# A change to a kernel

A Trainium2 kernel in Tile. Each change is traced through the code before it is run; then its result is given, and at the end why.

## The inputs

From the reference program:

~~~python
D_MODEL = 1024
BATCH = 1
SEQ = 256
DEPTH = 1
ATT_HEADS = 8
ATT_KV_HEADS = 2
ATT_HEAD_DIM = 64
ATT_GROUP = ATT_HEADS // ATT_KV_HEADS
WINDOW = 128
BLOCK = 128
ML_HEADS = 4
ML_HEAD_DIM = 128
ML_CHUNK = 64
CONV_WIDTH = 4
MEM_LEN = 256
X_HEADS = 4
X_HEAD_DIM = 128
N_GROUPS = 4
EXPERTS_PER_GROUP = 8
N_EXPERTS = N_GROUPS * EXPERTS_PER_GROUP
TOP_K = 2
D_EXPERT = 512
MOE_BLOCK = 128
EPS = 1e-6
ATT_Q = ATT_HEADS * ATT_HEAD_DIM
ATT_KV = ATT_KV_HEADS * ATT_HEAD_DIM
ML_W = ML_HEADS * ML_HEAD_DIM
MIX_WIDTH = ATT_Q + ML_W
IN_SPLITS = [ATT_Q, ATT_KV, ATT_KV, 2 * ML_W, ML_W, ML_W, 2 * ML_HEADS]
IN_COLS = sum(IN_SPLITS)
IN_OFFSETS = [int(v) for v in np.cumsum(IN_SPLITS)[:-1]]
DEPTH_2 = 2
N_MIXERS = 4
D_FF = 2816
REL_BUCKETS = 32
REL_MAX_DIST = 2048
REL_HEADS = 8
A_HEADS = 8
A_HEAD_DIM = D_MODEL // A_HEADS
IDX_HEADS = 8
IDX_DIM = 64
TOPK_MAX = 256
Q_BLOCK = 128
A_IN = 3 * D_MODEL + IDX_HEADS * IDX_DIM + IDX_DIM + IDX_HEADS
B_CHUNK = 128
B_GROUPS = 8
def setup_inputs(seed=0):
    out = dict(first_inputs(seed))
    for name, value in second_inputs(seed + 1).items():
        if name != "x":
            out[name + "_2"] = value
    return out
def setup_inputs(seed=0):
    import zlib
    import numpy as np
    out = dict(_drawn_inputs(seed))
    spreads = {}
    factors = {'norm_cross': 8.0,
     'norm_mem': 4.162,
     'b_router_group': 16.131,
     'b_router_expert': 4.452,
     'b_b_in_2': 4.06,
     'b_ln_g_2': 3.416,
     'b_ln_b_2': 8.0,
     'norm_ffn': 3.106,
     'b_b_sp_2': 3.334}
    for name, (base, spread) in spreads.items():
        noise = np.random.default_rng([zlib.crc32(name.encode()), seed]).standard_normal(out[name].shape)
        drawn = base * np.exp(spread * noise) if base else spread * noise
        out[name] = __import__('jax').numpy.asarray(drawn.astype(out[name].dtype))
    for name, factor in factors.items():
        out[name] = (out[name] * factor).astype(out[name].dtype)
    return out
~~~

## The kernel

This version passes the check below. Parts that the changes do not touch are left out, as marked.

~~~python
import math
from contextlib import ExitStack
import numpy as np
import concourse.bass as bass
import concourse.tile as tile
from concourse import mybir
F32 = mybir.dt.float32
F32R = mybir.dt.float32r
I32 = mybir.dt.int32
AF = mybir.ActivationFunctionType
ALU = mybir.AluOpType
AX = mybir.AxisListType
PSUM = bass.MemoryType.PSUM
DRAM = bass.MemoryType.DRAM
P = 128
S = 256
NT = 2
D = 1024
KD = 8
# ... lines 20 to 27 left out
NE = 32
DE = 512
CAP = 42
EPB = 3
NB = (NE + EPB - 1) // EPB
# ... lines 33 to 101 left out
def weight_plan(io, stages):
# ... lines 103 to 106 left out
        for kp in range(2):
# ... lines 108 to 116 left out
    def o(w, K):
        starts.update(range(len(plan), len(plan) + FINE_O))
        for half in range(2):
            for k0 in range(0, K, 4):
                kk = min(4, K - k0)
# ... lines 122 to 127 left out
    for s in stages:
# ... lines 129 to 144 left out
        elif s == "moe":
            first = len(plan)
# ... lines 147 to 178 left out
class Net:
    def __init__(self, ctx, tc, io, plan):
        self.tc, self.nc, self.io = tc, tc.nc, io
# ... lines 182 to 184 left out
        self.nrm, self.nxt, self.after = None, None, None
        plan, self.starts, self.experts = plan
        self.plan, self.at, self.prepared, self.fetched, self.raws, self.done = plan, 0, 0, 0, {}, {}
        self.cp = ctx.enter_context(tc.tile_pool(name="cst", bufs=1))
        self.rawp, self.live = [ctx.enter_context(tc.tile_pool(name="raw", bufs=R_RAW))], [0, 0]
        self.whp = ctx.enter_context(tc.tile_pool(name="wh", bufs=R_W))
        self.wlp = ctx.enter_context(tc.tile_pool(name="wl", bufs=R_W))
        self.xtp = ctx.enter_context(tc.tile_pool(name="xt", bufs=1))
        self.sm = ctx.enter_context(tc.tile_pool(name="sm", bufs=2))
# ... lines 194 to 225 left out
    def ptr(self):
        return self.ps.tile([P, 512], F32, name=self.n("ptr"), tag="tr", bufs=2)
    def pmi(self):
        return self.ps.tile([P, 512], F32, name=self.n("pmi"), tag="mi", bufs=2)
    def t(self, pool, shape, tag, bufs=1, dt=F32):
        return pool.tile(list(shape), dt, name=self.n(tag), tag=tag, bufs=bufs)
    def bcast(self, dst, row):
        self.nc.gpsimd.dma_start(dst, bass.AP(tensor=row.tensor, offset=row.offset,
                                              ap=[[0, P]] + [list(a) for a in row.ap]))
    def fetch(self, i):
        kk, n, parts, _ = self.plan[i]
        q = 0 if self.live[0] < R_RAW else 1
        self.live[q] += 1
        raw = self.rawp[q].tile([P, 2048], F32, name=self.n("raw"), tag="raw")
        r = raw[:, :kk * n].rearrange("p (k n) -> p k n", k=kk)
        for src, off, cols in parts:
            self.nc.sync.dma_start(r[:, :, off:off + cols], src.rearrange("(k p) n -> p k n", p=P))
        self.raws[i] = q, r
    def prepare(self, i):
        kk, n, _, pair = self.plan[i]
        q, raw = self.raws.pop(i)
        self.live[q] -= 1
        hi = self.whp.tile([P, 2048], F32R, name=self.n("wh"), tag="wh")
        lo = self.wlp.tile([P, 2048], F32R, name=self.n("wl"), tag="wl")
# ... lines 250 to 265 left out
    def piece(self, kk, n):
        i = self.at
        self.at += 1
        assert self.plan[i][:2] == (kk, n), (i, self.plan[i][:2], kk, n)
        self.ahead(i)
        return self.done.pop(i)
# ... lines 272 to 283 left out
    def mm3(self, ps, ah, al, bh, bl, start, stop):
        mm = self.nc.tensor.matmul
        mm(ps, ah, bh, start=start, stop=False)
        mm(ps, ah, bl, start=False, stop=False)
        mm(ps, al, bh, start=False, stop=stop)
    def split(self, hi, lo, src):
        self.nc.scalar.copy(hi, src)
        self.nc.vector.tensor_tensor(lo, src, hi.bitcast(F32), ALU.subtract)
    def rsqrt(self, v):
        nc = self.nc
        sh = list(v.shape)
        def tl(tag, dt=F32):
            return self.sm.tile(sh, dt, name=self.n(tag), tag=tag, bufs=2)
# ... lines 297 to 310 left out
        o = self.sm.tile(sh, F32, name=self.n("rs_o"), tag="rs_o", bufs=3)
        nc.vector.scalar_tensor_tensor(o, q, 1.5 * 0.375, y, op0=ALU.add, op1=ALU.mult)
        return o
    def stats(self, x, ss, col, w=512):
        for t in range(NT):
            junk = self.sm.tile([P, 512], F32, name=self.n("junk"), tag="junk", bufs=1)
            self.nc.scalar.activation(junk[:, :w], x[:, t], AF.Square, accum_out=ss[:, t, col:col + 1])
    def rstd(self, ss, n, ncol=2):
        nc = self.nc
        v = self.sm.tile([P, NT], F32, name=self.n("rv"), tag="rv", bufs=2)
        if ncol == 2:
            nc.vector.tensor_tensor(v, ss[:, :, 0], ss[:, :, 1], ALU.add)
            src = v
        else:
            src = ss[:, :, 0]
        nc.vector.tensor_scalar(v, src, 1.0 / n, EPS, op0=ALU.mult, op1=ALU.add)
        return self.rsqrt(v)
    def transp(self, src, k0, hi, lo, d0, nk, g=None):
        nc = self.nc
        for k in range(nk):
            pt = self.ptr()[:, :S]
            for t in range(NT):
                nc.tensor.transpose(pt[:, t * P:(t + 1) * P], src[:, t, (k0 + k) * P:(k0 + k + 1) * P], self.ident)
            if g is None:
                self.split(hi[:, d0 + k], lo[:, d0 + k], pt)
            else:
                gc = self.g(g[0], g[1], k) if isinstance(g, tuple) else g[:, k:k + 1]
                nc.scalar.activation(hi[:, d0 + k], pt, AF.Copy, scale=gc)
                nc.vector.scalar_tensor_tensor(lo[:, d0 + k], pt, gc, hi[:, d0 + k].bitcast(F32),
                                               op0=ALU.mult, op1=ALU.subtract)
    def xt(self, pool=None, bufs=1):
        pool = pool or self.xtp
        return (pool.tile([P, KD, S], F32R, name=self.n("xh"), tag="xh", bufs=bufs),
                pool.tile([P, KD, S], F32R, name=self.n("xl"), tag="xl", bufs=bufs))
    def b8(self, pool):
        return pool.tile([P, 2048], F32, name=self.n("b8"), tag="b8", bufs=4)
    def b4(self, pool, n=1024):
        return pool.tile([P, 1024], F32, name=self.n("b4"), tag="b4", bufs=8)[:, :n]
    def norm_half(self, half):
        name, off = self.nxt
        if half == 0:
            self.nrm = self.xt() + (self.t(self.sm, [P, NT, 2], "ss", 2),)
        hi, lo, ss = self.nrm
        k0 = half * 4
        if name == "norm_ffn":
            xT = hi.bitcast(F32)
            for k in range(k0, k0 + 4):
                pt = self.ptr()[:, :S]
                for t in range(NT):
                    self.nc.tensor.transpose(pt[:, t * P:(t + 1) * P], self.x[:, t, k * P:(k + 1) * P], self.ident)
                if k % 2 == 0:
                    self.nc.scalar.activation(xT[:, k], pt, AF.Copy, scale=self.g(name, 0, k))
# ... lines 363 to 368 left out
        else:
            self.transp(self.x, k0, hi, lo, k0, 4, (name, off + k0))
        self.stats(self.x[:, :, half * 512:half * 512 + 512], ss, half)
        if half == 1:
            self.nrm = (hi, lo, self.rstd(ss, D))
    def norm_T(self, name, off):
        if self.nrm is None:
            self.nxt = (name, off)
            for half in range(2):
                self.norm_half(half)
        assert self.nxt == (name, off)
        out, self.nrm, self.nxt = self.nrm, None, self.after
        return out
    def rows_of(self, pool, rstd):
        nc = self.nc
        dg = self.t(pool, [P, NT, P], "rdg")
        for t in range(NT):
            nc.vector.tensor_scalar(dg[:, t], self.ident, rstd[:, t:t + 1], None, op0=ALU.mult)
        pr = self.pmi()[:, :S]
        nc.tensor.matmul(pr, self.ones, dg.rearrange("p t s -> p (t s)"), start=True, stop=True)
# ... lines 389 to 413 stand in the diff
        nc.vector.tensor_tensor(v, v, r1, ALU.mult)
        nc.vector.tensor_tensor(v, v, r1, ALU.mult)
        nc.vector.tensor_scalar(v, v, 1.0 / D, EPS, op0=ALU.mult, op1=ALU.add)
# ... lines 417 to 426 stand in the diff
        for kp in range(2):
            wh, wl = self.piece(4, n)
            for k in range(4):
                kk = kp * 4 + k
                for t in range(NT):
                    tt = slice(t * P, t * P + P)
                    self.mm3(acc[t][:, :n], xt[0][:, kk, tt], xt[1][:, kk, tt], wh[:, k], wl[:, k],
                             kk == 0, kk == KD - 1)
            if mid and kp == 0:
# ... lines 436 to 438 left out
    def projB(self, xt, evac, n=256):
        wh, wl = self.piece(KD, n)
        for j in range(n // P):
            cs = slice(j * P, j * P + P)
            ps = self.acc()[:, :S]
            for k in range(KD):
                self.mm3(ps, wh[:, k, cs], wl[:, k, cs], xt[0][:, k], xt[1][:, k], k == 0, k == KD - 1)
            evac(j, ps)
    def outproj(self, hi, lo, K, scale, mid=None, end=None):
        nc = self.nc
        for half in range(2):
            cs = slice(half * 512, half * 512 + 512)
            acc = [self.acc() for _ in range(NT)]
            def step(k, t, wh, wl):
                tt = slice(t * P, t * P + P)
                self.mm3(acc[t], hi[:, k, tt], lo[:, k, tt], wh, wl, k == 0, k == K - 1)
            def add(t):
                nc.vector.scalar_tensor_tensor(self.x[:, t, cs], acc[t], scale, self.x[:, t, cs],
                                               op0=ALU.mult, op1=ALU.add)
            stop = K
            if end and half == 1:
                stop = 4 * (-(-K // 4) - R_W)
            for k0 in range(0, stop, 4):
                kk = min(4, K - k0)
                wh, wl = self.piece(kk, 512)
                for k in range(kk):
                    for t in range(NT):
                        step(k0 + k, t, wh[:, k], wl[:, k])
                    if half == 0 and mid and k0 + k == 3:
                        mid()
                    if half == 1 and self.nxt and k0 + k == max(K // 2 - 1, 2):
                        self.norm_half(0)
            if stop < K:
                w = [self.piece(min(4, K - k0), 512) for k0 in range(stop, K, 4)]
                for t in range(NT):
                    for k in range(stop, K):
                        wh, wl = w[(k - stop) // 4]
                        step(k, t, wh[:, k % 4], wl[:, k % 4])
                    add(t)
                    end(half, t)
            else:
                for t in range(NT):
                    add(t)
                    if end:
                        end(half, t)
        if self.nxt:
            self.norm_half(1)
    def final_norm(self, pool, row, out):
        nc = self.nc
        gb = self.t(pool, [P, D], "gb")
        self.bcast(gb, row)
        y = self.t(pool, [P, NT, D], "y")
        ss = self.t(self.sm, [P, NT, 2], "ss", 2)
        def end(half, t):
            cs = slice(half * 512, half * 512 + 512)
            junk = self.sm.tile([P, 512], F32, name=self.n("junk"), tag="junk", bufs=1)
            nc.scalar.activation(junk, self.x[:, t, cs], AF.Square, accum_out=ss[:, t, half:half + 1])
            nc.vector.tensor_tensor(y[:, t, cs], self.x[:, t, cs], gb[:, cs], ALU.mult)
            if half == 0:
                return
            v = self.t(self.sm, [P, 1], "fv", 2)
            nc.vector.tensor_tensor(v, ss[:, t, 0:1], ss[:, t, 1:2], ALU.add)
            nc.vector.tensor_scalar(v, v, 1.0 / D, EPS, op0=ALU.mult, op1=ALU.add)
            r = self.rsqrt(v)
            nc.scalar.activation(y[:, t, 0:512], y[:, t, 0:512], AF.Copy, scale=r)
            nc.vector.tensor_scalar(y[:, t, 512:], y[:, t, 512:], r, None, op0=ALU.mult)
            nc.scalar.dma_start(out[t * P:(t + 1) * P, 0:512], y[:, t, 0:512])
            nc.sync.dma_start(out[t * P:(t + 1) * P, 512:], y[:, t, 512:])
# ... lines 507 to 513 stand in the diff
            hlo = self.t(pool, [P, KF, S], "hlo", 1, F32R)
            rel = self.rel_rows(pool, dp) if dp else None
            turn = None
            for jt in range(DFF // 256):
                if jt == 3 and rel:
                    rel()
                hn = self.t(pool, [P, NT, 256], "hn", 2)
                def evac(t, ps):
                    sg = self.t(pool, [P, 256], "sg", 2)
                    nc.scalar.activation(sg, ps[:, :256], AF.Silu, scale=rstd[:, t:t + 1])
                    nc.vector.scalar_tensor_tensor(hn[:, t], ps[:, 256:], rstd[:, t:t + 1], sg,
                                                   op0=ALU.mult, op1=ALU.mult)
                self.projA((hi, lo), 512, evac, turn)
                def turn(hn=hn, jt=jt):
                    pt = self.ptr()
# ... lines 529 to 534 left out
            self.outproj(hhi, hlo, KF, 0.5, turn, self.final_norm(pool, *last) if last else None)
    def mix(self):
        nc, io = self.nc, self.io
        with self.tc.tile_pool(name="mix", bufs=1) as pool:
            hi, lo, rstd = self.norm_T("norm_mix", 0)
            xt = (hi, lo)
            rB = self.rows_of(pool, rstd)
# ... lines 542 to 545 left out
            nc.vector.tensor_scalar(r8, rstd, 0.125, None, op0=ALU.mult)
# ... lines 547 to 549 left out
            for b in range(2):
                self.projB(xt, lambda j, ps, b=b: nc.scalar.copy(qT[:, 2 * b + j], ps))
# ... lines 552 to 556 left out
            self.projB(xt, evkv)
# ... lines 558 to 560 left out
            pv = self.ptr()
            for t in range(NT):
                nc.tensor.transpose(pv[:, t * P:(t + 1) * P], vT[:, t * P:(t + 1) * P], self.ident)
            for t in range(NT):
                nc.scalar.activation(va[:, t], pv[:, t * P:(t + 1) * P], AF.Copy, scale=rstd[:, t:t + 1])
# ... lines 566 to 568 left out
            ssa = self.t(self.sm, [P, NT, 2], "ss", 2)
            self.stats(att, ssa, 0)
            ra = self.rstd(ssa, 512, 1)
# ... lines 572 to 574 left out
            self.projB(xt, lambda j, ps: nc.scalar.copy(gT, ps), n=P)
            gt = self.t(pool, [P, NT, 8], "gt")
            gp = self.ptr()[:, :S].rearrange("p (t n) -> p t n", t=NT)
            for t in range(NT):
                nc.tensor.transpose(gp[:, t], gT[:, t * P:(t + 1) * P], self.ident)
            for t in range(NT):
                nc.vector.scalar_tensor_tensor(gt[:, t], gp[:, t, P - 8:], rstd[:, t:t + 1], self.bg, op0=ALU.mult,
# ... lines 582 to 584 left out
            for b in range(4):
                self.projB(xt, lambda j, ps, b=b: nc.vector.tensor_tensor(xp[:, 2 * b + j], ps, rB, ALU.mult))
            ssm = self.t(self.sm, [P, NT, 2], "ss", 2)
            for half in range(2):
                self.stats(m[:, :, half * 512:half * 512 + 512], ssm, half)
            rm = self.rstd(ssm, D)
            for t in range(NT):
                nc.vector.tensor_scalar(m[:, t], m[:, t], rm[:, t:t + 1], None, op0=ALU.mult)
            self.memT = self.xt(self.keep)
            self.transp(m, 0, self.memT[0], self.memT[1], 0, KD, ("norm_mem", 0))
            ml = self.mlstm_gates(pool, gt)
            for c in range(8):
                cv = self.t(pool, [P, S], "cv", 2)
                nc.scalar.activation(cv, xp[:, c], AF.Identity, scale=self.g("conv_w", 24, c),
# ... lines 599 to 604 left out
                nc.scalar.activation(th, cv, AF.Tanh, scale=0.5)
# ... lines 606 to 609 left out
            self.projA(xt, 512, lambda t, ps: nc.scalar.activation(vm[:, t], ps, AF.Copy, scale=rstd[:, t:t + 1]))
            hr = self.t(pool, [P, NT], "hr")
            nc.vector.tensor_scalar(hr, rstd, 0.5, None, op0=ALU.mult)
            self.projA(xt, 512, lambda t, ps: nc.scalar.activation(so[:, t], ps, AF.Tanh, scale=hr[:, t:t + 1]))
# ... lines 614 to 670 left out
    def mlstm_gates(self, pool, gt):
# ... lines 672 to 678 left out
        nc.scalar.activation(e, e, AF.Exp, scale=-1.0)
# ... lines 680 to 722 left out
        nc.scalar.activation(em, em, AF.Exp, scale=-1.0)
# ... lines 724 to 742 left out
    def mlstm_out(self, pool, ml, vm, so):
# ... lines 744 to 765 left out
        for b in range(NT):
            sq = self.t(self.sm, [P, 512], "junk", 1)
# ... lines 768 to 776 left out
    def cross(self):
        nc, io = self.nc, self.io
        hi, lo, rstd = self.norm_T("norm_cross", 0)
        with self.tc.tile_pool(name="cross", bufs=1) as pool:
            qT = self.t(pool, [P, 4, S], "xq")
            for b in range(2):
                self.projB((hi, lo), lambda j, ps, b=b: nc.vector.tensor_copy(qT[:, 2 * b + j], ps))
            sc = self.t(pool, [P, NT], "xsc")
            nc.vector.tensor_scalar(sc, rstd, 1.0 / math.sqrt(128.0), None, op0=ALU.mult)
# ... lines 786 to 791 left out
            for t in range(NT):
# ... lines 793 to 795 left out
                for h0 in range(0, 4, 2):
# ... lines 797 to 803 left out
                    for i in range(2):
                        h = h0 + i
                        nc.scalar.activation(p[:, h], pv[:, i], AF.Exp, bias=mx[:, h:h + 1], scale=sc[:, t:t + 1],
# ... lines 807 to 811 left out
                for c in range(2):
                    pt = self.ptr()
                    for h in range(4):
                        nc.tensor.transpose(pt[:, h * P:(h + 1) * P], p[:, h, c * P:(c + 1) * P], self.ident)
                    v = pt.rearrange("p (h s) -> p h s", h=4)
                    (nc.scalar.copy if c == 0 else nc.vector.tensor_copy)(pT[:, c, :, t * P:(t + 1) * P], v)
            self.projA(self.memT, 512, lambda t, ps: nc.scalar.copy(mv[:, t], ps))
            for h in range(4):
                po = self.pmi()[:, :S]
                for c in range(2):
# ... lines 822 to 828 stand in the diff
            mv = self.v
            base, m3, rb = mv["base"], mv["m3"], mv["rb"]
            g4, g32 = mv["g4"], mv["g32"]
            esel = self.t(pool, [P, NB, NE], "esel")
            nc.gpsimd.dma_start(esel, io["c_esel"].rearrange("p (b e) -> p b e", b=NB))
            iota = self.t(pool, [P, S], "iota")
            nc.gpsimd.iota(iota, pattern=[[1, S]], base=0, channel_multiplier=0,
                           allow_small_or_imprecise_dtypes=True)
            xT, _, rstd = self.norm_T("norm_ffn", 0)
# ... lines 838 to 840 left out
            lp = self.ptr()[:, :72].rearrange("p (t n) -> p t n", t=NT)
            for t in range(NT):
                nc.tensor.transpose(lp[:, t], lT[:, t * P:(t + 1) * P], self.ident[:36, :36])
            xsh = self.t(pool, [P, NT, D], "xsh", 1, F32R)
            xsl = self.t(pool, [P, NT, D], "xsl", 1, F32R)
            for t in range(NT):
                xs = self.t(pool, [P, D], "xs", 1)
                nc.scalar.activation(xs, self.x[:, t], AF.Copy, scale=rstd[:, t:t + 1])
                nc.scalar.copy(xsh[:, t], xs)
                nc.gpsimd.tensor_tensor(xsl[:, t], xs, xsh[:, t].bitcast(F32), ALU.subtract)
# ... lines 851 to 855 left out
            for t in range(NT):
                nc.vector.scalar_tensor_tensor(lg[:, t], lp[:, t], rstd[:, t:t + 1], rb, op0=ALU.mult, op1=ALU.add)
            gl, el = lg[:, :, 0:4], lg[:, :, 4:36]
            def first(v, mx, idx, n, tag):
# ... lines 860 to 869 left out
            gi = least(first(gl, [gm[:, t:t + 1] for t in range(NT)], g4, 4, "rg"), "rgi")
            off = rt("roff", 4)
            for t in range(NT):
                nc.vector.tensor_scalar(off[:, t], g4, gi[:, t:t + 1], 1.0, op0=ALU.is_equal, op1=ALU.subtract)
            me = rt("rme", NE)
            nc.vector.scalar_tensor_tensor(me.rearrange("p t (g e) -> p t g e", g=4),
                                           off[:, :, :, None].to_broadcast([P, NT, 4, 8]), -NEG,
# ... lines 877 to 880 left out
            q1 = first(me, [m8[:, t, 0:1] for t in range(NT)], g32, NE, "r1")
            q2 = first(me, [m8[:, t, 1:2] for t in range(NT)], g32, NE, "r2")
# ... lines 883 to 886 left out
            A = self.t(pool, [P, NT, NE], "rA", 1, F32R)
            G, A1, A2 = rt("rG", NE), rt("rA1", NE), rt("rA2", NE)
# ... lines 889 to 895 left out
            rp = self.pmi()[:, :2 * NE].rearrange("p (t n) -> p t n", t=NT)
# ... lines 897 to 900 left out
            ov, rk = rt("rov", NE), rt("rrk", NE)
            nc.vector.tensor_scalar(ov, rp, float(CAP), 2.0 ** 20, op0=ALU.is_ge, op1=ALU.mult)
            nc.vector.tensor_tensor(rk, rp, base[:, None, :].to_broadcast([P, NT, NE]), ALU.add)
            nc.vector.tensor_tensor(rk, rk, ov, ALU.add)
            for t in range(NT):
                for i, a in enumerate((A1, A2)):
                    jk = self.t(pool, [P, NE], "rjk", 4)
                    nc.vector.scalar_tensor_tensor(jk, a[:, t], 1.0, rk[:, t], op0=ALU.mult, op1=ALU.mult,
                                                   accum_out=pos[:, i, t:t + 1])
            Go = self.t(pool, [P, NT, NE], "rGo")
            flag = self.t(pool, [P, 1], "rflag", 1, I32)
            tm = rt("rtm", NE)
            def weights():
                ge = rt("rge", 4)
                nc.vector.tensor_tensor(ge, gl, wide(gm, 4), ALU.subtract)
                nc.scalar.activation(ge, ge, AF.Exp)
                gs, ex, sm, p1, p2 = (rt("r" + q, 1) for q in ("gs", "ex", "sm", "p1", "p2"))
                nc.vector.tensor_reduce(gs, ge, axis=AX.X, op=ALU.add)
                nc.vector.tensor_tensor(ex, m8[:, :, 1], m8[:, :, 0], ALU.subtract)
                nc.scalar.activation(ex, ex, AF.Exp)
                nc.vector.scalar_tensor_tensor(sm, ex, 1.0, gs, op0=ALU.add, op1=ALU.mult)
                nc.vector.reciprocal(p1, sm)
                nc.vector.tensor_tensor(p2, ex, p1, ALU.mult)
                nc.vector.tensor_tensor(G, A1, wide(p1, NE), ALU.mult)
                nc.vector.tensor_tensor(tm, A2, wide(p2, NE), ALU.mult)
                nc.vector.tensor_tensor(G, G, tm, ALU.add)
            def count_over():
                nc.vector.scalar_tensor_tensor(Go, ov, 2.0 ** -20, G, op0=ALU.mult, op1=ALU.mult)
# ... lines 929 to 932 left out
                nc.vector.tensor_copy(flag, fp)
            st = {}
            def prep(grp):
                nblk = min(2, NB - 2 * grp)
                ns = nblk * P
                Sg = self.t(pool, [P, NT, S], "Sg", 2, F32R)
                for t in range(NT):
# ... lines 940 to 943 left out
                    s1 = self.t(pool, [P, S], "s1", 1)
                    nc.vector.tensor_scalar(s1, iota, pp[:, 0:1], None, op0=ALU.is_equal)
                    nc.vector.scalar_tensor_tensor(Sg[:, t], iota, pp[:, 1:2], s1, op0=ALU.is_equal, op1=ALU.add)
                xb = self.xt(pool if grp % 2 else None)
                st[grp] = (Sg, xb)
                for k in range(KD):
                    pt = self.ptr()[:, :ns]
                    i = 0
                    for t in range(NT):
                        for src in (xsh, xsl):
# ... lines 954 to 957 left out
                    nc.scalar.activation(xb[0][:, k, :ns], pt, AF.Copy, scale=gc)
                    nc.vector.scalar_tensor_tensor(xb[1][:, k, :ns], pt, gc, xb[0][:, k, :ns].bitcast(F32),
                                                   op0=ALU.mult, op1=ALU.subtract)
                    yield
                for b in range(grp * 2, grp * 2 + nblk):
                    sl = slice((b % 2) * P, (b % 2) * P + P)
                    pt = self.ptr()
                    for t in range(NT):
                        nc.tensor.transpose(pt[:, t * P:(t + 1) * P], Sg[:, t, sl].bitcast(F32), self.ident)
                    ST = self.t(pool, [P, S], "ST", 4, F32R)
                    nc.scalar.copy(ST, pt[:, :S])
                    pg = self.ptr()[:, :NE]
                    for t in range(NT):
                        nc.tensor.matmul(pg, Sg[:, t, sl].bitcast(F32), G[:, t], start=t == 0, stop=t == 1)
                    gcol = self.t(pool, [P, 1], "gcol", 4)
                    jk2 = self.t(pool, [P, NE], "rjk2", 2)
                    nc.vector.scalar_tensor_tensor(jk2, pg, 1.0, esel[:, b], op0=ALU.mult, op1=ALU.mult,
# ... lines 975 to 1010 stand in the diff
                elif i == KD:
                    count_over()
# ... lines 1013 to 1018 stand in the diff
                    gen = prep(grp + 1)
                sl = slice((b % 2) * P, (b % 2) * P + P)
                xb = st[grp][1]
                h = self.expert_up(pool, e, (xb[0][:, :, sl], xb[1][:, :, sl]), m3[:, e % EPB:e % EPB + 1])
                if pend is not None:
                    down(*pend)
                pend = (e,) + h
                last = e == min(NE, (grp + 1) * 2 * EPB) - 1
# ... lines 1027 to 1034 stand in the diff
        with tc.If(rv > 0):
            xs = self.t(pool, [P, D], "xs", 1)
            xT = pool.tile([P, KD, S], F32R, name=self.n("xh"), tag="xh", bufs=1).bitcast(F32)
            def over_w():
                w = pool.tile([P, KD, S], F32R, name=self.n("xl"), tag="xl", bufs=1).bitcast(F32)
                return w.rearrange("p a b -> p (a b)").rearrange("p (k n) -> p k n", k=4)
            for t in range(NT):
                nc.vector.tensor_tensor(xs, xsh[:, t].bitcast(F32), xsl[:, t].bitcast(F32), ALU.add)
                for k in range(KD):
                    pt = self.ptr()[:, :P]
# ... lines 1045 to 1047 left out
            with tc.For_i(0, NE, 1) as e:
                gc = self.t(pool, [P, NT], "ogc", 1)
                nc.vector.tensor_copy(gc[:, :, None], Go[:, :, bass.ds(e, 1)])
                hs = []
                gu = [[self.acc() for _ in range(NT)] for _ in range(2)]
                for wi, name in enumerate(("w_e_gate", "w_e_up")):
                    for kp in range(2):
                        r = over_w()
                        nc.sync.dma_start(r, io[name][0, bass.ds(e, 1), kp * 512:kp * 512 + 512].rearrange(
                            "o (k p) n -> p (o k) n", p=P))
                        for k in range(4):
                            kk = kp * 4 + k
                            for t in range(NT):
                                nc.tensor.matmul(gu[wi][t], xT[:, kk, t * P:(t + 1) * P], r[:, k], start=kk == 0,
                                                 stop=kk == KD - 1)
                for t in range(NT):
                    sg = self.t(pool, [P, 512], "esg", 2)
                    nc.scalar.activation(sg, gu[0][t], AF.Silu)
                    h = self.t(pool, [P, 512], "eh", 2)
                    nc.vector.tensor_tensor(h, gu[1][t], sg, ALU.mult)
                    pt = self.ptr()
                    for k in range(4):
                        nc.tensor.transpose(pt[:, k * P:(k + 1) * P], h[:, k * P:(k + 1) * P], self.ident)
                    hT = self.t(pool, [P, 4, P], "ehh", 2, F32R).bitcast(F32)
                    nc.vector.tensor_copy(hT, pt.rearrange("p (k s) -> p k s", k=4))
                    hs.append(hT)
                for hf in range(2):
                    cs = slice(hf * 512, hf * 512 + 512)
                    r = over_w()
                    nc.sync.dma_start(r, io["w_e_down"][0, bass.ds(e, 1), :, cs].rearrange(
                        "o (k p) n -> p (o k) n", p=P))
                    for t in range(NT):
                        py = self.pmi()
                        for k in range(4):
                            nc.tensor.matmul(py, hs[t][:, k], r[:, k], start=k == 0, stop=k == 3)
                        nc.vector.scalar_tensor_tensor(self.x[:, t, cs], py, gc[:, t:t + 1], self.x[:, t, cs],
                                                       op0=ALU.mult, op1=ALU.add)
    def expert_up(self, pool, e, xb, mcol):
        nc, io = self.nc, self.io
        gu = []
        for name in ("w_e_gate", "w_e_up"):
            ps = self.acc()
            for kp in range(2):
                wh, wl = self.piece(4, 512)
                for k in range(4):
                    kk = kp * 4 + k
                    self.mm3(ps, xb[0][:, kk], xb[1][:, kk], wh[:, k], wl[:, k], kk == 0, kk == KD - 1)
            gu.append(ps)
        sg = self.t(pool, [P, 512], "esg", 2)
        nc.scalar.activation(sg, gu[0], AF.Silu)
        h = self.t(pool, [P, 512], "eh", 2)
        nc.vector.scalar_tensor_tensor(h, gu[1], mcol, sg, op0=ALU.mult, op1=ALU.mult)
        pt = self.ptr()
        for k in range(4):
            nc.tensor.transpose(pt[:, k * P:(k + 1) * P], h[:, k * P:(k + 1) * P], self.ident)
        hh = self.t(pool, [P, 4, P], "ehh", 2, F32R)
# ... lines 1104 to 1118 stand in the diff
        nc.gpsimd.dma_start(oneh, io["c_rel"])
        tab = self.t(pool, [REL_BUCKETS, 8], "atab")
        nc.gpsimd.dma_start(tab, io["rel_table_2"])
        scr = dp.tile([8, 384], F32, name="ascr")
        self.rel = dp.tile([P, 8 * 384], F32, name="ascr2")
        def run():
            ps = self.pmi()[:8, :384]
            nc.tensor.matmul(ps, tab, oneh, start=True, stop=True)
# ... lines 1127 to 1129 left out
            self.bcast(self.rel, scr.rearrange("h i -> (h i)"))
        return run
    def mixer_a(self):
        nc, io = self.nc, self.io
        with self.tc.tile_pool(name="ma", bufs=1) as pool, self.tc.tile_pool(name="mad", bufs=1, space=DRAM) as dp:
            lgs = [self.t(pool, [P, 8, P], "alg0"), self.t(pool, [P, 8, S], "alg1")]
            if self.rel is None:
                self.rel_rows(pool, dp)()
            a = self.rel[:, :]
            for b, nk in ((0, P), (1, S)):
                off = a.offset + 127 + (S - nk)
                nc.gpsimd.dma_start(lgs[b], bass.AP(tensor=a.tensor, offset=off, ap=[[8 * 384 - 1, P], [384, 8], [1, nk]]))
            hi, lo, rstd = self.norm_T("norm_g_2", 8)
            xt = (hi, lo)
            rB = self.rows_of(pool, rstd)
# ... lines 1145 to 1151 left out
            self.projB(xt, evki, n=P)
            wp = self.ptr()[:, :P].rearrange("p (t n) -> p t n", t=NT)
            for t in range(NT):
                nc.tensor.transpose(wp[:, t], wT[64:P, t * P:(t + 1) * P], self.ident[64:P, 64:P])
            for b in range(2):
                self.projB(xt, lambda j, ps, b=b: nc.vector.tensor_copy(qi[:, 2 * b + j], ps))
            wi = self.t(pool, [P, NT, 8], "awi")
            r2 = self.t(pool, [P, NT], "ar2")
            nc.vector.scalar_tensor_tensor(r2, rstd, 8.0 ** -0.5, rstd, op0=ALU.mult, op1=ALU.mult)
# ... lines 1161 to 1164 left out
            nc.vector.tensor_scalar(rq, rstd, 128.0 ** -0.5, None, op0=ALU.mult)
            order = (0, 2, 4, 6, 1, 3, 5, 7)
            for b in range(NT):
# ... lines 1168 to 1170 left out
                for h0 in range(0, 8, hb):
# ... lines 1172 to 1178 left out
                    nc.scalar.activation(rl, ps, AF.Relu, scale=0.125)
# ... lines 1180 to 1189 left out
                for _ in range(8):
# ... lines 1191 to 1195 left out
            for b in range(4):
                self.projB(xt, lambda j, ps, b=b: nc.scalar.copy(qT[:, 2 * b + j], ps))
            for b in range(4):
                self.projB(xt, lambda j, ps, b=b: nc.vector.tensor_tensor(kT[:, 2 * b + j], ps, rB, ALU.mult))
            v = self.t(pool, [P, NT, D], "av")
# ... lines 1201 to 1239 left out
            for c in range(2):
                self.projA(xt, 512,
                           lambda t, ps, c=c: nc.scalar.activation(v[:, t, c * 512:c * 512 + 512], ps, AF.Copy,
                                                                   scale=rstd[:, t:t + 1]),
# ... lines 1244 to 1246 left out
    def mixer_b(self):
        nc, io = self.nc, self.io
        H = 3072
        with self.tc.tile_pool(name="mb", bufs=1) as pool:
            wsT = self.t(pool, [P, 8, P], "wsT")
            bsT = self.t(pool, [P, 8], "bsT")
            hi, lo, rstd = self.norm_T("norm_g_2", 32)
            xt = (hi, lo)
            vn = self.t(pool, [P, NT, H], "vn")
            st = self.t(pool, [P, NT, 6, 6], "st")
# ... lines 1257 to 1262 left out
            def spatial_weights():
# ... lines 1264 to 1269 left out
                pt = self.ptr()[:, :8]
                nc.tensor.transpose(pt, bs, self.ident[:8, :8])
                nc.scalar.copy(bsT, pt)
            def zact(dst, ps, bb, t):
                z = self.t(pool, [P, 512], "zz", 2)[:, :ps.shape[-1]]
                nc.vector.scalar_tensor_tensor(z, ps, rstd[:, t:t + 1], bb, op0=ALU.mult, op1=ALU.add)
                nc.scalar.activation(dst, z, AF.Gelu_apprx_tanh)
            for c in range(6):
                bb = self.t(pool, [P, 512], "bb", 2)
                self.bcast(bb, io["b_b_in_2"][0, H + c * 512:H + (c + 1) * 512])
                def evv(t, ps, c=c, bb=bb):
                    dst = vn[:, t, c * 512:(c + 1) * 512]
                    zact(dst, ps, bb, t)
                    nc.vector.bn_stats(st[:, t, c], dst)
                self.projA(xt, 512, evv)
# ... lines 1285 to 1287 left out
            for t in range(NT):
                nc.vector.bn_aggr(mv[:, t], st[:, t])
# ... lines 1290 to 1292 left out
            out = [[self.acc() for _ in range(NT)] for _ in range(2)]
            def upper(g):
                cs = slice(g * 384, (g + 1) * 384)
                bb = self.t(pool, [P, 512], "bb", 2)[:, :384]
                self.bcast(bb, io["b_b_in_2"][0, cs])
                ua = [self.pmi()[:, :384] for _ in range(NT)]
                for kp in range(2):
                    wh, wl = self.piece(4, 384)
                    for k in range(4):
                        kk = kp * 4 + k
                        for t in range(NT):
                            tt = slice(t * P, t * P + P)
                            self.mm3(ua[t], hi[:, kk, tt], lo[:, kk, tt], wh[:, k], wl[:, k], kk == 0, kk == KD - 1)
# ... lines 1306 to 1309 left out
            def norm_v(g):
                cs = slice(g * 384, (g + 1) * 384)
                for t in range(NT):
                    nc.vector.tensor_scalar(vn[:, t, cs], vn[:, t, cs], mv[:, t, 0:1], lr[:, t:t + 1],
                                            op0=ALU.subtract, op1=ALU.mult)
                nc.vector.tensor_tensor(vn[:, :, cs], vn[:, :, cs], lng[:, None, cs].to_broadcast([P, NT, 384]), ALU.mult)
                nc.vector.tensor_tensor(vn[:, :, cs], vn[:, :, cs], lnb[:, None, cs].to_broadcast([P, NT, 384]), ALU.add)
            def spatial(g, u):
                cs = slice(g * 384, (g + 1) * 384)
                for t in range(NT):
                    ps = self.ptr()[:, :384]
                    nc.tensor.matmul(ps, wsT[:, g], vn[:, t, cs], start=True, stop=True)
                    nc.vector.scalar_tensor_tensor(u[:, t], ps, bsT[:, g:g + 1], u[:, t], op0=ALU.add, op1=ALU.mult)
            def turned(u):
                yh = self.t(pool, [P, 3, S], "yTh", 2, F32R)
                yl = self.t(pool, [P, 3, S], "yTl", 2, F32R)
                self.transp(u, 0, yh, yl, 0, 3)
                return yh, yl
            def lower(g, y, half):
                wh, wl = self.piece(3, 512)
                for k in range(3):
                    for t in range(NT):
                        tt = slice(t * P, t * P + P)
                        self.mm3(out[half][t], y[0][:, k, tt], y[1][:, k, tt], wh[:, k], wl[:, k],
                                 g == 0 and k == 0, g == 7 and k == 2)
                    if half == 1 and g == 7 and k == 1 and self.nxt:
# ... lines 1336 to 1349 left out
            for half in range(2):
                c2 = slice(half * 512, half * 512 + 512)
                lower(7, y, half)
                for t in range(NT):
                    nc.vector.tensor_tensor(self.x[:, t, c2], out[half][t], self.x[:, t, c2], ALU.add)
            if self.nxt:
                self.norm_half(1)
STAGES = ("mix", "cross", "moe", "fin1", "f00", "ma", "f01", "f10", "mb", "f11", "fin2")
NORMS = {"mix": ("norm_mix", 0), "cross": ("norm_cross", 0), "moe": ("norm_ffn", 0), "ma": ("norm_g_2", 8),
         "f01": ("norm_g_2", 16), "f10": ("norm_g_2", 24), "mb": ("norm_g_2", 32), "f11": ("norm_g_2", 40)}
def body(tc, io, out, stages=STAGES):
    with ExitStack() as ctx:
        net = Net(ctx, tc, io, weight_plan(io, stages))
        with ExitStack() as first:
            for s, following in zip(stages, stages[1:] + (None,)):
                net.after = NORMS.get(following)
                if s == "mix":
                    net.keep = first.enter_context(tc.tile_pool(name="keep", bufs=1))
                    net.mix()
                elif s == "cross":
# ... lines 1370 to 1376 stand in the diff
                elif s == "ma":
                    net.mixer_a()
                elif s == "f01":
                    net.ffn(16, 0, 1)
                elif s == "f10":
                    net.ffn(24, 1, 0)
                elif s == "mb":
                    net.mixer_b()
                elif s == "f11":
                    net.ffn(40, 1, 1, last=(io["final_g_2"], out) if following == "fin2" else None)
        if stages[-1] != "fin2":
            for t in range(NT):
                tc.nc.sync.dma_start(out[t * P:(t + 1) * P], net.x[:, t])
_INS = ["x", "mem", "norm_mix", "w_in", "b_gates", "conv_w", "conv_b", "att_sinks", "norm_att_out", "norm_ml_out",
        "w_out", "norm_cross", "norm_mem", "w_cq", "w_ckv", "w_co", "norm_ffn", "w_router_group", "b_router_group",
        "w_router_expert", "b_router_expert", "w_e_gate", "w_e_up", "w_e_down", "norm_final", "norm_g_2",
        "final_g_2", "ffn_w_in_2", "ffn_w_out_2", "rel_table_2", "a_w_in_2", "a_w_out_2", "b_w_in_2", "b_b_in_2",
        "b_ln_g_2", "b_ln_b_2", "b_w_sp_2", "b_b_sp_2", "b_w_out_2"]
def kernel(**inputs):
# ... lines 1396 to 1399 left out
    given["x"] = given["x"].reshape(S, D)
    given["mem"] = given["mem"].reshape(S, D)
    given = layout(given)
    arrays, io = {}, {}
    for name, a in given.items():
        arrays[f"in_{name}_dram"] = a
        io[name] = nc.dram_tensor(f"in_{name}_dram", a.shape, mybir.dt.from_np(a.dtype), kind="ExternalInput").ap()
    out = nc.dram_tensor("out_0_dram", (S, D), F32, kind="ExternalOutput").ap()
# ... lines 1408 to 1410 left out
    return r.results[0]["out_0_dram"].reshape(1, S, D)
~~~

## The check

Each version is built for the chip and then run in the instruction-level simulator with its race detector on. The run must end, and the outputs must be finite and agree with the reference within bounds. A version can fail by a data race, a semaphore race, a deadlock, NaN or inf, wrong values, a read of memory that it has not written, or a refusal by the build. The simulator fills memory that was never written with NaN and refuses most reads of bytes that still belong to an earlier tile. Tile gives a tile its slot at its first write; tiles of one tag take their slots in the order in which the code first writes them, while other ready work may be reordered; a deadlock over slots is found when the kernel is built.

## Change 1, to the kernel above

~~~diff
--- before.py
+++ after.py
@@ -389,25 +389,28 @@
         rB = self.t(pool, [P, S], "rB")
         nc.scalar.copy(rB, pr)
         return rB
-    def norm2_T(self, off):
+    def norm2_start(self, pool, off):
         nc = self.nc
-        self.nxt = self.after
-        hi, lo = self.xt()
         gg = self.t(self.sm, [P, KD], "gg", 1)
         a, b = VEC["norm_final"], VEC["norm_g_2"] + off
         nc.vector.tensor_tensor(gg, self.vecT[:, a:a + KD], self.vecT[:, b:b + KD], ALU.mult)
-        s1 = self.t(self.sm, [P, NT, 2], "ss", 2)
-        s2 = self.t(self.sm, [P, NT, 2], "ss2", 1)
-        with self.tc.tile_pool(name="fn", bufs=1) as pool:
-            gb = self.t(pool, [P, D], "gb")
-            self.bcast(gb, self.io["norm_final"])
-            for half in range(2):
-                cs = slice(half * 512, half * 512 + 512)
-                self.transp(self.x, half * 4, hi, lo, half * 4, 4, gg[:, half * 4:half * 4 + 4])
-                self.stats(self.x[:, :, cs], s1, half)
-                for t in range(NT):
-                    nc.vector.tensor_tensor(self.x[:, t, cs], self.x[:, t, cs], gb[:, cs], ALU.mult)
-                self.stats(self.x[:, :, cs], s2, half)
+        gb = self.t(pool, [P, D], "gb")
+        self.bcast(gb, self.io["norm_final"])
+        self.n2 = gg, gb, self.t(self.sm, [P, NT, 2], "ss", 2), self.t(self.sm, [P, NT, 2], "ss2", 1)
+    def norm2_half(self, half):
+        nc = self.nc
+        gg, gb, s1, s2 = self.n2
+        if half == 0:
+            self.nrm = self.xt()
+        hi, lo = self.nrm[:2]
+        cs = slice(half * 512, half * 512 + 512)
+        self.transp(self.x, half * 4, hi, lo, half * 4, 4, gg[:, half * 4:half * 4 + 4])
+        self.stats(self.x[:, :, cs], s1, half)
+        for t in range(NT):
+            nc.vector.tensor_tensor(self.x[:, t, cs], self.x[:, t, cs], gb[:, cs], ALU.mult)
+        self.stats(self.x[:, :, cs], s2, half)
+        if half == 0:
+            return
         r1 = self.rstd(s1, D)
         v = self.t(self.sm, [P, NT], "v2", 1)
         nc.vector.tensor_tensor(v, s2[:, :, 0], s2[:, :, 1], ALU.add)
@@ -417,10 +420,15 @@
         r2 = self.rsqrt(v)
         r = self.t(self.sm, [P, NT], "r12", 1)
         nc.vector.tensor_tensor(r, r1, r2, ALU.mult)
+        self.r1 = r1
+        self.nrm = (hi, lo, r)
+    def norm2_T(self):
+        (hi, lo, r), self.nrm, self.nxt = self.nrm, None, self.after
         for t in range(NT):
             for half in range(2):
                 cs = slice(half * 512, half * 512 + 512)
-                nc.vector.tensor_scalar(self.x[:, t, cs], self.x[:, t, cs], r1[:, t:t + 1], None, op0=ALU.mult)
+                self.nc.vector.tensor_scalar(self.x[:, t, cs], self.x[:, t, cs], self.r1[:, t:t + 1], None,
+                                             op0=ALU.mult)
         return hi, lo, r
     def projA(self, xt, n, evac, mid=None):
         acc = [self.acc() for _ in range(NT)]
@@ -507,7 +515,7 @@
         return end
     def ffn(self, off, i, j, first=False, dp=None, last=None):
         nc, io = self.nc, self.io
-        hi, lo, rstd = self.norm2_T(off) if first else self.norm_T("norm_g_2", off)
+        hi, lo, rstd = self.norm2_T() if first else self.norm_T("norm_g_2", off)
         KF = DFF // P
         with self.tc.tile_pool(name=self.n("ffn"), bufs=1) as pool:
             hhi = self.t(pool, [P, KF, S], "hhi", 1, F32R)
@@ -822,7 +830,7 @@
                     nc.tensor.matmul(po, mv[:, c, h * P:(h + 1) * P], pT[:, c, h], start=c == 0, stop=c == 1)
                 self.split(oh[:, h], ol[:, h], po)
             self.outproj(oh, ol, 4, 1.0)
-    def moe(self):
+    def moe(self, norm2=None):
         nc, io = self.nc, self.io
         with self.tc.tile_pool(name="moe", bufs=1) as pool:
             self.fetch_more()
@@ -975,36 +983,55 @@
                                                    accum_out=gcol)
                     st["b", b] = (ST, gcol)
                     yield
+            back = []
+            def gathered(b, hf, yb):
+                yh, yl = back[-1][1:]
+                gcol = st["b", b][1]
+                nc.scalar.activation(yh[:, hf], yb[hf], AF.Copy, scale=gcol)
+                nc.vector.scalar_tensor_tensor(yl[:, hf], yb[hf], gcol, yh[:, hf].bitcast(F32),
+                                               op0=ALU.mult, op1=ALU.subtract)
+            def spread(hf):
+                cs = slice(hf * 512, hf * 512 + 512)
+                for t in range(NT):
+                    pu = self.ptr()
+                    tt = slice(t * P, t * P + P)
+                    for n, (ST, yh, yl) in enumerate(back):
+                        nc.tensor.matmul(pu, ST[:, tt], yh[:, hf], start=n == 0, stop=False)
+                        nc.tensor.matmul(pu, ST[:, tt], yl[:, hf], start=False, stop=n == len(back) - 1)
+                    nc.vector.tensor_tensor(self.x[:, t, cs], pu, self.x[:, t, cs], ALU.add)
             def down(e, hh, hl):
                 b = e // EPB
                 exps = [q for q in range(b * EPB, b * EPB + EPB) if q < NE]
                 if e == exps[0]:
                     st["y"] = [self.pmi() for _ in range(2)]
+                    back.append((st["b", b][0],) + tuple(self.t(pool, [P, 2, 512], q, 2, F32R) for q in ("yh", "yl")))
                 yb = st["y"]
-                self.expert_down(e, hh, hl, yb, e == exps[0], e == exps[-1])
-                if e != exps[-1]:
-                    return
-                ST, gcol = st["b", b]
-                yh = self.t(pool, [P, 2, 512], "yh", 2, F32R)
-                yl = self.t(pool, [P, 2, 512], "yl", 2, F32R)
-                for hf in range(2):
-                    nc.scalar.activation(yh[:, hf], yb[hf], AF.Copy, scale=gcol)
-                    nc.vector.scalar_tensor_tensor(yl[:, hf], yb[hf], gcol, yh[:, hf].bitcast(F32),
-                                                   op0=ALU.mult, op1=ALU.subtract)
-                back = st.setdefault("back", [])
-                back.append((ST, yh, yl))
-                if b % 2 == 0 and b < NB - 1:
+                w = [self.piece(2, 1024) for _ in range(2)] if e == NE - 1 else None
+                def part(kk, hf, wh, wl):
+                    cs = slice(hf * 512, hf * 512 + 512)
+                    self.mm3(yb[hf], hh[:, kk], hl[:, kk], wh[:, kk % 2, cs], wl[:, kk % 2, cs],
+                             e == exps[0] and kk == 0, e == exps[-1] and kk == 3)
+                if e < NE - 1:
+                    for kp in range(2):
+                        wh, wl = self.piece(2, 1024)
+                        for k in range(2):
+                            for hf in range(2):
+                                part(kp * 2 + k, hf, wh, wl)
+                    if e == exps[-1]:
+                        for hf in range(2):
+                            gathered(b, hf, yb)
+                        if b % 2:
+                            for hf in range(2):
+                                spread(hf)
+                            back.clear()
                     return
                 for hf in range(2):
-                    cs = slice(hf * 512, hf * 512 + 512)
-                    for t in range(NT):
-                        pu = self.ptr()
-                        tt = slice(t * P, t * P + P)
-                        for n, (ST, yh, yl) in enumerate(back):
-                            nc.tensor.matmul(pu, ST[:, tt], yh[:, hf], start=n == 0, stop=False)
-                            nc.tensor.matmul(pu, ST[:, tt], yl[:, hf], start=False, stop=n == len(back) - 1)
-                        nc.vector.tensor_tensor(self.x[:, t, cs], pu, self.x[:, t, cs], ALU.add)
-                back.clear()
+                    for kk in range(4):
+                        part(kk, hf, *w[kk // 2])
+                    gathered(b, hf, yb)
+                    spread(hf)
+                    if norm2 is not None:
+                        self.norm2_half(hf)
             for i, _ in enumerate(prep(0)):
                 if i == 0:
                     weights()
@@ -1013,6 +1040,8 @@
             pend = None
             gen = iter(())
             for e in range(NE):
+                if e == 5:
+                    self.overflow(pool, flag, xsh, xsl, Go)
                 b = e // EPB
                 grp = b // 2
                 if e == grp * 2 * EPB + 2 and grp + 1 < (NB + 1) // 2:
@@ -1027,8 +1056,9 @@
                 for i, _ in enumerate(gen):
                     if i >= 2 and not last:
                         break
+            if norm2 is not None:
+                self.norm2_start(pool, norm2)
             down(*pend)
-            self.overflow(pool, flag, xsh, xsl, Go)
     def overflow(self, pool, flag, xsh, xsl, Go):
         nc, io, tc = self.nc, self.io, self.tc
         rv = nc.values_load(flag[0:1, 0:1], min_val=0, max_val=2 * S)
@@ -1104,15 +1134,6 @@
         hl = self.t(pool, [P, 4, P], "ehl", 2, F32R)
         self.split(hh, hl, pt.rearrange("p (k s) -> p k s", k=4))
         return hh, hl
-    def expert_down(self, e, hh, hl, yb, first, last):
-        for kp in range(2):
-            wh, wl = self.piece(2, 1024)
-            for k in range(2):
-                kk = kp * 2 + k
-                for hf in range(2):
-                    cs = slice(hf * 512, hf * 512 + 512)
-                    self.mm3(yb[hf], hh[:, kk], hl[:, kk], wh[:, k, cs], wl[:, k, cs],
-                             first and kk == 0, last and kk == 3)
     def rel_rows(self, pool, dp):
         nc, io = self.nc, self.io
         oneh = self.t(pool, [REL_BUCKETS, 384], "aoneh")
@@ -1370,7 +1391,7 @@
                     net.cross()
                     first.close()
                 elif s == "moe":
-                    net.moe()
+                    net.moe(0 if following == "fin1" else None)
                 elif s == "f00":
                     net.ffn(0, 0, 0, "fin1" in stages,
                             ctx.enter_context(tc.tile_pool(name="rel", bufs=1, space=DRAM)) if following == "ma" else None)
~~~

### Trace

1. Hunks in order.
 - `norm2_T` is split into `norm2_start` (tiles `gg`, `gb`, `ss`, `ss2`), `norm2_half` (`xt()`, `ptr`, `self.x`) and a short `norm2_T` (scales `self.x` by `self.r1`).
 - `ffn` calls `norm2_T()` without an offset; `moe` takes `norm2`.
 - `down` absorbs `expert_down`; it gains `gathered` and `spread`, with tags `yh`, `yl`, `mi`, `tr`. Expert 31 runs half by half over two held weight pieces.
 - In the expert loop, `self.overflow(...)` moves from after the last `down` to the top of trip `e == 5`. Its tags are `xs`, `xh`, `xl`, acc, `mi`, `tr`, `ogc`, `esg`, `eh`, `ehh`.
 - `norm2_start` precedes the last `down`; `expert_down` is deleted; `body` passes `0` when `following == "fin1"`.

2. Names and state of the split norm. `norm2_half(0)` sets `self.nrm = self.xt()`, a pair, and half 1 reads `self.nrm[:2]`. Half 1 then stores `(hi, lo, r)`, which `norm2_T` unpacks. `self.r1` comes from `rsqrt`, whose output tag `rs_o` has 3 buffers. `r1` and `r2` are the two taken in half 1, and nothing printed calls `rsqrt` before `norm2_T` uses `self.r1`. `self.nxt` during moe is what `norm_T("norm_ffn", 0)` left, `self.after`, which is `NORMS.get("fin1")`, so None. In f00, `norm2_T` reads `self.after`, then `NORMS["ma"]`. This closes at `self.nxt = self.nrm, None, self.after`.

3. Does `norm2_half` see final values of `x`? In `down(31)` each half runs `part`, `gathered`, `spread(hf)`, then `self.norm2_half(hf)`. Half 0 scales only columns 0 to 511, and `spread(1)` adds only to columns 512 to 1023. Blocks 0 to 9 were spread at the odd blocks 1, 3, 5, 7, 9, and block 10 stands alone in `back`. The values agree with the former order, provided every addition to `x` is earlier; that explains why `overflow` had to move ahead. `xt()` takes the `xtp` slot; group 5 is odd and uses `pool`, while group 4 ends with expert 29. No conflict appears there.

4. Arithmetic of `down`. `NB` is (32+2)//3 = 11; block 10 holds experts 30 and 31. For `e == 30`, `exps[0]` is 30, so `yb` is allocated and `start` is true at `kk == 0`. For 31, `start` is false, and `stop` is true at `kk == 3`. `part` uses `wh[:, kk % 2, cs]`: for `kk = kp * 2 + k` that is `k`, as in the deleted code. The two halves accumulate in separate `pmi` tiles. `back` gets an entry per block at its first expert, so `back[-1]` in `gathered` is the current block; at an odd block two entries are summed and cleared, matching 2 buffers of `yh` and `yl`. Holding two pieces in `w` asks for two of the `R_W` weight buffers; the value of `R_W` is on a line left out.

5. What is live at the moved `overflow`? Trips by hand: `e = 0` sets `pend` to 0; `e = 1` runs `down(0)`; `e = 2` runs `down(1)`; `e = 3` runs `down(2)`, closing block 0; `e = 4` runs `down(3)`. Expert 3 is `exps[0]` of block 1, so `st["y"] = [self.pmi() for _ in range(2)]` is made and both tiles are written. At the top of `e = 5`, `pend` is expert 4. The block 1 accumulators are thus open, and their reads by `gathered` come in `down(5)`, called in trip 6.

6. Can `overflow` take its `mi` slot? `pmi` is `tag="mi", bufs=2`, and both slots belong to block 1. In `overflow`, `py = self.pmi()` is written by a matmul inside `tc.For_i` within `with tc.If(rv > 0)`. Its slot frees only after `gathered(1, ...)` has read `yb`. Could `down(4)` and `down(5)` run ahead of the conditional? `down(5)` needs `hh` from `expert_up(5)`, traced after `overflow`. That in turn takes tags `esg`, `eh` and `ehh`, each with 2 buffers, which the `overflow` body writes first in code order. Same-tag first writes keep code order, so `expert_up(5)`'s `h` follows the conditional's `h`. The conditional is scheduled as one discrete unit, so it cannot be left half-way to let `down(5)` through. This is a cycle: conditional, then expert 5, then `gathered`, then the `mi` slot, then the conditional.

7. Is there a second collision, in `xh`? Trip 2 meets `e == grp * 2 * EPB + 2` with `grp` 0, so `gen = prep(1)`. Its line `xb = self.xt(pool if grp % 2 else None)` picks `pool` for group 1, tag `xh`, one buffer. Each of trips 2, 3 and 4 advances `gen` three yields, breaking at `i >= 2`: nine by the top of trip 5. The eight `k` yields are past, so both `xb` tiles are fully written. Their readers are `expert_up(6)` to `expert_up(11)`, through `xb = st[grp][1]`.

8. `overflow` makes `xT = pool.tile([P, KD, S], ... tag="xh", bufs=1)` in the same pool, and `over_w` does the same with `xl`. Writing `xT` requires the release of group 1's `xb[0]`, which requires expert 11's matmuls, all traced later. Those experts need `esg`, `eh` and `ehh` tiles in order behind the conditional's, so this closes a cycle too. In the former place, after `down(31)`, all group 5 readers stood earlier, so the same tags freed.

9. Would the input avoid the conditional at run time? `rv` may be zero, but the slots are allocated when the schedule is built, whatever `flag` holds. Nor is it a read of replaced data: release depends on all accessors of the earlier tile, so the new tile waits rather than overwriting. `flag` and `Go` themselves are ready, since `count_over()` runs during `prep(0)`, ahead of the loop.

10. Remaining: `gb` adds 4 KiB per partition to the moe pool; the pool's total cannot be formed from the printed lines. Engines and operand dtypes of the moved instructions are unchanged, and PSUM stays with TensorE, ScalarE and VectorE as the Trainium skill's page "PSUM — Partial Sum Buffer" requires.

11. Weighing: the norm split and the per-half ending close. The call at `e == 5` asks for a `mi` slot held by block 1 and for `xh` and `xl` slots held by group 1, each freed only by work ordered after the conditional. Both cycles exist on every schedule and are met at build, before any value is computed. The forecast is a slot deadlock.

Verdict before the run: it deadlocks (chance of passing: 4 in 100).

### Result

The version deadlocked.

~~~text
DeadlockException: Deadlock detected!
Tile rpp1105_5467 (needed by I-5468, InstTensorScalarPtr from kernel.py::951) is waiting for a slot of tag 'rpp' of pool 'moe' (bufs=2); all of that tag's slots are held by rpp918_4598, rpp920_4603.
Tile s1921_4605 (needed by I-4606, InstTensorScalarPtr from kernel.py::953) is waiting for a slot of tag 's1' of pool 'moe' (bufs=1); all of that tag's slots are held by s1919_4600.
Tile Sg917_4597 (needed by I-4602, InstTensorScalarPtr from kernel.py::954) is waiting for a slot of tag 'Sg' of pool 'moe' (bufs=2); all of that tag's slots are held by Sg502_2684, Sg730_3728.
Tile wh622_3214 (needed by I-3216, InstTensorCopy from kernel.py::263) is waiting for a slot of tag 'wh' of pool 'wh' (bufs=3); all of that tag's slots are held by wh564_2959, wh567_2977, wh619_3196.
Tile xh577_3034 (needed by I-3032, BassTileConditionalBlock from kernel.py::1065) is waiting for a slot of tag 'xh' of pool 'moe' (bufs=1); all of that tag's slots are held by xh507_2695.
Tile raw625_3231 (needed by I-3232, InstDMACopy from kernel.py::242) is waiting for a slot of tag 'raw' of pool 'raw' (bufs=4); all of that tag's slots are held by raw563_2957, raw566_2975, raw618_3194, raw621_3212.
If the tiles on a line above must be live at the same time, raise bufs= for their tag or give some of them another tag.
  line 1429, in kernel: with tile.TileContext(nc) as tc:
~~~

## Trying a fix

Step 8 found it: `BassTileConditionalBlock` needs xh577_3034 in pool 'moe', bufs=1, held by group 1's xh507_2695. The call must precede `prep(1)`, every open `mi` pair, and any pending `ehh` tile, since `hs` keeps both buffers; only the point before the loop satisfies all three.

~~~diff
--- before.py
+++ after.py
@@ -1040,7 +1040,6 @@
             pend = None
             gen = iter(())
+            self.overflow(pool, flag, xsh, xsl, Go)
             for e in range(NE):
-                if e == 5:
-                    self.overflow(pool, flag, xsh, xsl, Go)
                 b = e // EPB
                 grp = b // 2
~~~

Before trip 0, `count_over()` has run, group 0 sits in `xtp`, no expert is pending and no accumulator is open, so the conditional waits only for earlier work. All additions to a half of `x` still precede that half's `norm2_half`. The risks are the left-out prefetch lines, reuse of moe slots after a conditional loop, and the 4 KiB of `gb` in a pool whose total is unknown. These weigh less than the closed cycles. Chance of passing: 83 in 100.

The patched version passed the check.

The run confirms that the version builds and that its outputs stay within bounds with the call before trip 0. That every addition to a half of `x` precedes that half's `norm2_half` follows from the code; the run does not show whether `rv > 0` held, so it may not have tested the conditional's own additions. The patched version was not run on a chip. The patch cures the fault and keeps the split norm. "must precede `prep(1)`" is too strict for the `xh` tag taken alone: at the top of trip 13 `expert_up(11)` and `down(11)` are past, so `xh` and `mi` are free. What rules that place out is `ehh`, since expert 12's `hh` is still pending.

## Why change 1 failed

The rule comes from Tile's slot order: tiles of one tag are first written in code order, and a slot frees only after every use of its earlier tile. Before the change, the call stood after the last `down(*pend)`, so every reader of the borrowed tags came earlier in the code. At `e == 5` the readers of group 1's `xh` tile, `expert_up(6)` to `expert_up(11)`, come later.

The code shows a further cycle at `e == 5`, which the message does not list. `pend` holds expert 4's `hh` in one of two `ehh` slots until `down(4)`, later in the code, while `hs` keeps two `hT` tiles of that tag alive at once. A block that keeps n tiles of a tag alive needs at least n slots whose earlier tiles have their last use scheduled before the block. Before trip 0 no `hh` exists, so both slots are free.

On a chip. The build stops while the instructions are being ordered, so no program exists and nothing reaches a chip.

The trace in hindsight. Steps 7 and 8 decided it: the run reports their `xh` tile, though not `xl`, and the nine yields in trips 2 to 4 recount correctly. Step 6's `mi` cycle follows from the code, but the message does not list `mi`, so the run does not confirm it. The patched version lacks it, because before the loop no `down` has allocated `st["y"]`. The trace used `ehh` only for ordering and missed that expert 4's pending `hh` holds one of the two slots while `hs` needs both. Step 4 left `R_W` open; the message shows `bufs=3` for `wh`, enough for two held pieces.

To carry over. When a block that borrows pool tags is moved into the middle of a pipelined loop, list for each tag which tiles are live at the new place and whether their last readers come later in the code. Count at least the block's simultaneously live tiles against the slots then free.
